# A change to a kernel

A Trainium2 kernel in raw Bass. Each change is traced through the code before it is run; then its result is given, and at the end why.

## The inputs

From the reference program:

~~~python
D_MODEL = 1024
BATCH = 1
SEQ = 256
DEPTH = 1
HEAD_DIM = 64
A_Q_HEADS = 8
A_KV_HEADS = 2
A_WINDOW = 128
B_GROUPS = ((128, 1), (512, 4), (2048, 16))
B_HEADS_PER_GROUP = 8
A_WIDTH = A_Q_HEADS * HEAD_DIM
B_WIDTH = B_HEADS_PER_GROUP * HEAD_DIM
N_BRANCHES = 2
N_BUCKETS = 32
MAX_DISTANCE = 1024
REL_HEADS = A_Q_HEADS + len(B_GROUPS) * B_HEADS_PER_GROUP
PROJ_SIZES = (A_WIDTH, A_KV_HEADS * HEAD_DIM, A_KV_HEADS * HEAD_DIM,
              len(B_GROUPS) * B_WIDTH, len(B_GROUPS) * B_WIDTH, len(B_GROUPS) * B_WIDTH,
              A_WIDTH, B_WIDTH, N_BRANCHES * D_MODEL)
IN_WIDTH = sum(PROJ_SIZES)
EPS = 1e-6
NEG_INF = -1e30
DEPTH_2 = 2
BRANCH_W = D_MODEL // 2
N_BRANCH = 3
NSA_HEADS = 8
NSA_GROUPS = 2
NSA_HPG = NSA_HEADS // NSA_GROUPS
NSA_DH = BRANCH_W // NSA_HEADS
NSA_KV = NSA_GROUPS * NSA_DH
CMP_BLOCK = 32
CMP_STRIDE = 16
CMP_HIDDEN = 2 * NSA_DH
SEL_BLOCK = 64
SEL_TOPK = 8
WINDOW = 512
Q_BLOCK = 128
RET_HEADS = 4
RET_DK = RET_DV // 2
def setup_inputs(seed=0):
    out = dict(first_inputs(seed))
    for name, value in second_inputs(seed + 1).items():
        if name != "x":
            out[name + "_2"] = value
    return out
def setup_inputs(seed=0):
    import zlib
    import numpy as np
    out = dict(_drawn_inputs(seed))
    spreads = {}
    factors = {'norm_gain': 8.0,
     'q_norm_a': 8.0,
     'k_norm_a': 8.0,
     'q_norm_b': 8.0,
     'k_norm_b': 8.0,
     'sink_a': 8.0,
     'b_merge': 8.0,
     'cmp_pe_k_2': 29.328,
     'ret_gn_2': 23.12,
     'conv_b_2': 162.706,
     'conv_ln_b_2': 51.696,
     'rel_table_2': 8.0,
     'norm_mix_2': 8.0,
     'cmp_w1_k_2': 8.0,
     'cmp_w2_k_2': 8.0,
     'cmp_pe_v_2': 8.0,
     'cmp_w1_v_2': 8.0,
     'cmp_w2_v_2': 8.0,
     'conv_w_2': 5.464,
     'conv_ln_g_2': 50.353,
     'norm_mlp_2': 8.0}
    for name, (base, spread) in spreads.items():
        noise = np.random.default_rng([zlib.crc32(name.encode()), seed]).standard_normal(out[name].shape)
        drawn = base * np.exp(spread * noise) if base else spread * noise
        out[name] = jnp.asarray(drawn.astype(out[name].dtype))
    for name, factor in factors.items():
        out[name] = (out[name] * factor).astype(out[name].dtype)
    return out
~~~

## The kernel

This version passes the check below. Parts that the changes do not touch are left out, as marked.

~~~python
from contextlib import ExitStack
import numpy as np
import concourse.bass as bass
from concourse import mybir
F32 = mybir.dt.float32
F32R = mybir.dt.float32r
ALU = mybir.AluOpType
ACT = mybir.ActivationFunctionType
AX = mybir.AxisListType
P = 128
TOKENS, D = 256, 1024
NB = TOKENS // P
KC = D // P
HD = 64
H = 8
HALF = 4 * 512
PAIRS = [0, 4, 1, 5, 2, 6, 3, 7]
SLOTS = 6
HI_SLOTS = 3
# ... lines 20 to 27 left out
TOEP = 3 * P
RUN = 2 * P
A_ROW, B_ROW = 2 * 3 * RUN, 2 * 5 * RUN
ROW = A_ROW + B_ROW + 512
# ... lines 32 to 41 left out
NORMED = ["qa", "kava", "qb0", "qb1", "qb2", "kb0", "kb1", "kb2"]
# ... lines 43 to 45 left out
FIRST_WIDE = ["ga", "gb", "mg0", "mg1", "mg2", "mg3"]
# ... lines 47 to 59 left out
FIRST_HALVES = halves_of(FIRST_PANELS, ())
# ... lines 61 to 63 left out
def transposed(name):
    return [f"{name}{b}" for b in range(NB)]
def by_columns(name):
    return [f"{name}{b}{i}" for i in range(2) for b in range(NB)]
def units_first():
    return [("A", h, 1) for h in PAIRS] + [("B", h, 2) for h in range(H)]
# ... lines 70 to 85 left out
def make_plan(panels, steps, slots, extra):
    steps = list(steps)
    plan = {}
    for p in panels:
        for s in range(KC):
            at = []
# ... lines 92 to 95 left out
            plan[p, s] = at + [(e, 0) for e in extra.get((p, s), [])]
    assert not steps
    return plan
FIRST_PLAN = make_plan(FIRST_WIDE, pair_steps(units_first(), 0), range(KC), {("mg2", 3): ["yA"]})
# ... lines 100 to 107 left out
def plan_tiles(plan, units):
    out = []
    for steps in plan.values():
        for e, u, *g in steps:
            if e == "S":
                out += [score_tile(units[2 * u + i], g[0]) for i in range(2)]
            elif e == "T":
                out += [f"T{units[u][0]}{units[u][1]}{g}" for g in range(units[u][2])]
            elif e in ("R0", "R2"):
                out += [e, f"R{int(e[1]) + 1}"]
            elif e in ("rot", "oR", "cv", "cz", "y", "yA"):
                out += transposed(e)
# ... lines 120 to 128 stand in the diff
def last_half(name, p, halves):
    i = [h for h, _ in halves].index(name)
    return p.startswith("cmpH") or all(q != p for _, q in halves[i + 1:])
def used_before(name, halves):
    i = [h for h, _ in halves].index(name)
# ... lines 134 to 136 left out
class Turns:
    def __init__(self, names, buffers, before=None):
        self.before = before or [0] * buffers
        self.at, count = {}, list(self.before)
        start = sum(self.before)
        for i, n in enumerate(names):
            b = (start + i) % buffers
            self.at[n] = (b, count[b])
            count[b] += 1
        self.after = count
        self.each = [c - b for c, b in zip(count, self.before)]
class Part:
    def __init__(self, tiles, panels, halves, high, names, l):
        self.turns = dict(tile=tiles, panel=panels, half=halves, high=high)
        self.halves = names
        self.l = l
    def turn(self, kind, name):
        t = self.turns[kind]
        b, before = t.at[name]
        return b, before if self.l is None else self.l * t.each[b] + before
# ... lines 157 to 166 left out
def area_map(sizes):
    at, end = {}, 0
    for name, size in sizes:
        at[name] = (end, end + size)
        end += size
    return at, end
AREA_1, END_1 = area_map([
# ... lines 174 to 178 left out
BUCKETS = 32
# ... lines 180 to 184 left out
def within(name, skip, size):
    at = AREA_2[name][0] + skip
# ... lines 187 to 198 left out
LOW_OF_BRANCH = (AREA_2["yc"], AREA_2["brT_lo"], within("L", 0, 1024))
# ... lines 200 to 204 left out
AREA = max(END_1, END_2)
def block_kernel(nc, a, out):
    ctx = ExitStack()
    with ctx:
        def sb(name, *shape):
            return ctx.enter_context(nc.sbuf_tensor(name, [P, *shape], F32))
        def sem(name):
            return ctx.enter_context(nc.semaphore(name))
# ... lines 213 to 216 left out
        ring, ring_lo = both_types("ring", SLOTS + HI_SLOTS, HALF)
        hT_hi = ctx.enter_context(nc.sbuf_tensor("hT_high", [P, KC, TOKENS], F32R))
        hT_lo = ctx.enter_context(nc.sbuf_tensor("hT_low", [P, KC, TOKENS], F32R))
# ... lines 220 to 229 left out
        area, area_r = both_types("area", AREA)
# ... lines 231 to 237 left out
        def head_bias(kind, head, odd):
            at, n = (0, 3) if kind == "A" else (A_ROW, 5)
# ... lines 240 to 245 left out
        def one(name):
            if name == "sga":
                return decay[:, :, :].rearrange("p h t -> p (h t)")
            s, e = AREA_1[name]
            return area[:, s:e]
# ... lines 251 to 253 left out
        def parts(name, at, n):
            s = name[0] + at
            return area_r[:, s:s + n]
# ... lines 257 to 278 left out
        low = stat[:, 223:224]
        rstd_sq = st(232, 2)
        rstd_half = st(234, 2)
        ident_loaded = sem("identity_loaded")
# ... lines 283 to 291 stand in the diff
        par_loaded = sem("layer_parameters_loaded")
        bmerge_loaded = sem("merge_bias_loaded")
        gain_loaded = sem("norm_gain_loaded")
        x_high = sem("operand_high_part_ready")
        En_loaded = sem("layer_bias_loaded")
        E_loaded = [sem(f"head_bias{i}_loaded") for i in range(2)]
        E_used = sem("head_bias_used")
        half_loaded = [sem(f"half{i}_loaded") for i in range(SLOTS)]
        half_used = sem("half_used")
        high_ready = sem("high_part_ready")
# ... lines 302 to 360 left out
        part_1 = Part(TILES_1, PANELS_1, HALVES_1, HIGH_1, FIRST_HALVES, None)
# ... lines 362 to 380 left out
        def width_of(name):
            return 4 * 280 if name.startswith("vsg") else 4 * 256 if name.startswith("kava") else HALF
        def places(part, n):
            if n < len(part.halves):
                name = part.halves[n][0]
                slot, before = part.turn("half", name)
                return name, slot, before, part.turns["high"].at[name][0]
            name = LAYER_HALVES[n - len(part.halves)][0]
            slot, before = HALVES_2.at[name]
            if part.l is not None:
                before = part.l * HALVES_2.each[slot] + (HALVES_2.each[slot] + before)
            return name, slot, before, HIGH_2.at[name][0]
        def past_end(part, n):
            return part.l == LAYERS - 1 and n >= len(part.halves)
        def round_half(act, part, n):
            if past_end(part, n):
                return
            name, slot, before, hi = places(part, n)
            if n >= HI_SLOTS:
# ... lines 400 to 408 stand in the diff
        def round_after(act, part, *used):
            for half in used:
                round_half(act, part, index_of(part, half) + HI_SLOTS)
        def low_half(g, part, n):
            if past_end(part, n):
                return
            name, slot, _, hi = places(part, n)
            w = width_of(name)
            if part.l is None and n == 0:
                g.tensor_tensor(ring_lo[:, slot, 0:w // 2], ring[:, slot, 0:w // 2], ring_lo[:, SLOTS + hi, 0:w // 2], ALU.subtract)\
                 .then_inc(first_low, 1)
                g.wait_ge(high_ready, 1)
                g.tensor_tensor(ring_lo[:, slot, w // 2:w], ring[:, slot, w // 2:w], ring_lo[:, SLOTS + hi, w // 2:w], ALU.subtract)\
                 .then_inc(low_ready, 1)
                return
            g.wait_ge(high_ready, count(part, len(FIRST_HALVES), N_HALVES, n + 1))
            g.tensor_tensor(ring_lo[:, slot, 0:w], ring[:, slot, 0:w], ring_lo[:, SLOTS + hi, 0:w], ALU.subtract).then_inc(low_ready, 1)
        def next_ready(part, i, b):
            return (0 if part.l is None else 4 * (part.l + 1)) + 2 * i + b + 1
        def sorted_columns(t, i, b):
            return t[:, 4 * i:4 * i + 4, :].rearrange("p k (i b s) -> p k b i s", b=NB, s=2)[:, :, b]
        def first_branch_parts(t):
            if t == 0:
                return (parts(AREA_1["qaT"], 0, 1024).rearrange("p (c t) -> p c t", c=4),
                        decay_r[:, :, :])
            return [parts(AREA_1["qbT"], 1024 * i, 1024).rearrange("p (c t) -> p c t", c=4) for i in range(2)]
        def branch_parts(i):
            return [parts(at, skip, 1024).rearrange("p (c t) -> p c t", c=4)
                    for at, skip in ((AREA_2["brT"], 1024 * i), (LOW_OF_BRANCH[i], 0))]
        def hidden_parts():
            return [parts(AREA_2["ffT"], 8192 * i, 8192).rearrange("p (k t) -> p k t", k=32) for i in range(2)]
# ... lines 440 to 443 left out
        def tile_sem(part, name):
            return tile_evicted[part.turn("tile", name)[0]]
        def panel_sem(part, name):
            return panel_evicted[part.turn("panel", name)[0]]
# ... lines 448 to 458 left out
        def normed_out(v, part, i):
# ... lines 460 to 487 left out
            v.sem_inc(y_ready, 1)
# ... lines 489 to 515 left out
                for b in range(NB):
                    to = heads_of_group(y[:, b, :], i)
                    e = v.tensor_tensor(to, to, heads_of_group(yc[:, b, :], i), ALU.add)
                e.then_inc(y_ready, 1)
# ... lines 520 to 531 stand in the diff
                if i >= SLOTS:
                    wait_used(sp, part, part.halves[i - SLOTS][0])
                w = width_of(name)
                sp.dma_start(ring[:, slot, 0:w], source[:, 0:w]).then_inc(half_loaded[slot], 16)
            def load_first(i):
                name = FIRST_HALVES[i][0]
                load_half(part_1, name, a["w_first"][i])
# ... lines 539 to 548 stand in the diff
                load_first(i)
            sp.wait_ge(rows_stored, 16 * 3)
            Es = one("E").rearrange("p (s j) -> p s j", s=2)
            def load_bias(n):
                if n >= 2:
                    sp.wait_ge(E_used, n - 1)
                if n < 4:
                    for i in range(2):
                        for odd in range(2):
                            sp.dma_start(Es[odd:P:2, n % 2, i * TOEP:(i + 1) * TOEP], head_bias("A", n + 4 * i, odd))\
                              .then_inc(E_loaded[n % 2], 16)
                else:
                    for odd in range(2):
                        sp.dma_start(Es[odd:P:2, n % 2, 0:5 * P], head_bias("B", n - 4, odd)).then_inc(E_loaded[n % 2], 16)
            names = [h for h, _ in FIRST_HALVES]
# ... lines 564 to 567 left out
            sp.wait_ge(squares, NB)
            wait_done(sp, tile_done, part_1, "tile", "x11")
            sp.dma_start(x[:, :, :], a["x"].rearrange("(b p) d -> p b d", p=P)).then_inc(x_again, 16)
            used_at = {}
            for slot, steps in enumerate(FIRST_PLAN.values()):
# ... lines 573 to 585 left out
            sp.wait_ge(group_done, 4)
            sp.dma_start(two("En").rearrange("p (h j) -> p h j", h=H), toeplitz()).then_inc(En_loaded, 16)
            sp.dma_start(two("gain"), a["gains"][0].partition_broadcast(P)).then_inc(gain_loaded, 16)
            wait_done(sp, panel_done, part_1, "panel", "br01")
            sp.dma_start(decay[:, :, :], a["decay"]).then_inc(decay_loaded, 16)
            for i in range(SLOTS):
                name = LAYER_HALVES[i][0]
                slot = HALVES_2.at[name][0]
                wait_used(sp, part_1, FIRST_HALVES[len(FIRST_HALVES) - SLOTS + i][0])
                sp.dma_start(ring[:, slot, :], a["w_layers"][i]).then_inc(half_loaded[slot], 16)
            for l in range(LAYERS):
                part = layer(l)
                for i, (name, p) in enumerate(LAYER_HALVES):
                    if i >= SLOTS:
                        load_half(part, name, a["w_layers"][l * N_HALVES + i])
                    if name == "down0/6":
                        sp.wait_ge(squared, l * 8 + 8)
                        sp.dma_start(two("gain"), a["gains"][l + 1].partition_broadcast(P)).then_inc(gain_loaded, 16)
# ... lines 604 to 606 left out
                sp.wait_ge(panel_done[b], before + 1)
                sp.dma_start(par[:, :], a["par"][l + 1]).then_inc(par_loaded, 16)
                for i in range(SLOTS):
                    name = LAYER_HALVES[i][0]
                    slot = HALVES_2.at[name][0]
                    wait_used(sp, part, LAYER_HALVES[len(LAYER_HALVES) - SLOTS + i][0])
                    sp.dma_start(ring[:, slot, :], a["w_layers"][l * N_HALVES + (N_HALVES + i)]).then_inc(half_loaded[slot], 16)
            for b in range(NB):
                sp.wait_ge(result_ready, b + 1)
                sp.dma_start(out.rearrange("(b p) d -> b p d", p=P)[b], tok[:, b, :]).then_inc(stored, 16)
            sp.wait_ge(stored, 32)
            sp.wait_ge(par_loaded, 16 * LAYERS)
            for s in range(SLOTS):
                sp.wait_ge(half_loaded[s], 16 * (HALVES_2.after[s] + (LAYERS - 1) * HALVES_2.each[s]))
        @block.tensor
        def _(pe):
# ... lines 623 to 650 left out
            def rows_out(part, name, of, halves, width=512, plan=None, step=None, ready=None, after={}):
                ps, done = panel_for(part, name)
                for i, half in enumerate(halves):
                    if ready:
                        ready(i)
                    hi, lo = (w[:, 0:4 * width].rearrange("p (k n) -> p k n", k=4) for w in wait_parts(part, half))
# ... lines 657 to 672 left out
            def columns_out(part, name):
                ps, done = panel_for(part, name)
                for i in range(2):
                    hi, lo = (w.rearrange("p (k n) -> p k n", k=KC) for w in wait_parts(part, f"{name}/{i}"))
# ... lines 677 to 683 left out
            def columns_out_by_chunks(part, name, before_last, after):
                ps, done = panel_for(part, name)
                for group in range(2):
                    if group:
                        before_last()
                    for i in range(2):
                        hi, lo = (w.rearrange("p (k n) -> p k n", k=KC) for w in wait_parts(part, f"{name}/{i}"))
# ... lines 691 to 700 left out
            def turn(part, name, source, n=4, rows=P):
                ps, done = tile_for(part, name)
                for i in range(n):
                    mm = pe.transpose(ps[0:rows, i * P:(i + 1) * P], source(i), ident[:, :])
                mm.then_inc(done, 1)
            def turn_columns(part, name, rows, i, ready, base):
                pe.wait_ge(ready, base + (i + 1))
                for b in range(NB):
                    turn(part, f"{name}{b}{i}", lambda c: rows[:, b, (4 * i + c) * P:(4 * i + c + 1) * P])
# ... lines 710 to 712 left out
            def project_merged(part, branch, of, last_chunk, base):
                rows_out(part, branch, of, [f"{branch}/0"], after={2: lambda: turn_columns(part, "m", tok, 0, merged, base)})
# ... lines 715 to 717 left out
            def turn_next(part, i, b):
                pe.wait_ge(h_ready, next_ready(part, i, b))
                turn(part, f"n{b}{i}", lambda c: tok[:, b, (4 * i + c) * P:(4 * i + c + 1) * P])
            def turn_next_at(part, i, at):
                return {at + b: lambda b=b: turn_next(part, i, b) for b in range(NB)}
# ... lines 723 to 728 left out
            part = part_1
            onehot = parts(AREA_1["onehot"], 0, ROW)[0:2 * BUCKETS + 1, :].rearrange("p (t j) -> p t j", t=9)
            tabs = parts(AREA_1["tabs_parts"], 0, 40)[0:2 * BUCKETS + 1, :]
            def keep_clock(n):
# ... lines 733 to 743 stand in the diff
                def product(k, of, w, first=False, last=False):
                    for b in range(NB):
                        mm = pe.matmul(ps[:, b, :], of[:, k, b * P:(b + 1) * P], w[:, k % 4, :], start=first, stop=last)
                    return mm
                for i in range(2):
                    ks = range(4 * i, 4 * i + 4)
                    low, high = (ring_lo[:, s, :].rearrange("p (k n) -> p k n", k=4)
                                 for s in (part.turn("half", f"qa/{i}")[0], SLOTS + part.turn("high", f"qa/{i}")[0]))
                    pe.wait_ge(x_high, 2 * i + NB)
                    if i == 0:
                        pe.wait_ge(first_high, 1)
                    else:
                        pe.wait_ge(high_ready, 2)
                    for k in ks:
# ... lines 758 to 765 stand in the diff
                    if i == 0:
                        pe.wait_ge(first_low, 1)
                    else:
                        pe.wait_ge(low_ready, 2)
                    for k in ks:
                        if k == 2:
                            pe.wait_ge(low_ready, 1)
# ... lines 773 to 782 stand in the diff
                pe.matmul(ps[0:H, :], tabs[:, t * H:(t + 1) * H], onehot[:, i, :], start=True, stop=True).then_inc(done, 1)
            staged = tok[:, :, :].rearrange("p b (s n) -> p b s n", s=2)
            def turn_heads(n):
                p = NORMED[n]
                for b in range(NB):
                    pe.wait_ge(head_normed, NB * n + b + 1)
                    turn(part, f"{p}{b}", lambda c: staged[:, b, n % 2, c * P:(c + 1) * P], n=1 if p == "kava" else 4)
            for n, p in enumerate(FIRST_PANELS[:11]):
                between = {k: lambda i=i: head_bias_row(i) for (q, k), i in BIAS_AT.items() if q == p}
                if p == "qb0":
                    between[5] = lambda: turn_heads(0)
                if p == "qa":
                    first_panel()
                else:
                    rows_out(part, p, of_h, two_halves(p), 256 if p == "kava" else 512, after=between)
                if 2 <= n <= len(NORMED):
                    turn_heads(n - 1)
            qaT, kaT = one("qaT").rearrange("p (c t) -> p c t", c=4), one("kaT")
            qbT = one("qbT").rearrange("p (g c t) -> p g c t", g=3, c=4)
            kbT = one("kbT").rearrange("p (g c t) -> p g c t", g=3, c=4)
            va = one("va").rearrange("p (b n) -> p b n", b=2)
            vb = one("vb").rearrange("p (g b n) -> p g b n", g=3, b=2)
# ... lines 805 to 830 left out
            def open_group(u, base):
                if u % GROUP == 0 and (base is not None or u):
                    pe.wait_ge(group_evicted, u // GROUP if base is None else base + u // GROUP)
# ... lines 834 to 886 left out
            for l in range(LAYERS):
# ... lines 888 to 909 left out
                def compress(i):
                    name, half = (("cmpHk", "w1k"), ("cmpHv", "w1v"))[i]
# ... lines 912 to 971 left out
                def step_layer(e, u, g=0):
                    kind, h, _ = units[u]
# ... lines 974 to 1072 left out
        def _(act):
            def row_squares(b, n):
                return act.activation(tok[:, b, :], x[:, b, :], ACT.Square, accum_out=ss[:, b:b + 1]).then_inc(squares, 1)
            def evict_next(part, i, b):
                ps = tile_of(act, part, f"n{b}{i}")
                act.activation(hT_hi[:, 4 * i:4 * i + 4, b * P:(b + 1) * P], ps[:, :].rearrange("p (c t) -> p c t", c=4),
                               ACT.Copy).then_inc(x_high, 1)
            def finish_next(part):
                for b in range(NB):
                    act.wait_ge(h_ready, next_ready(part, 1, b))
                    if b:
                        act.wait_ge(squares, 2 + 4 * (0 if part.l is None else part.l + 1) + b)
                    act.activation(two("sq")[:, 0:D], x[:, b, :], ACT.Square, accum_out=ss[:, b:b + 1]).then_inc(squares, 1)
# ... lines 1086 to 1095 stand in the diff
            def evict_x(i, b):
                ps = tile_of(act, part, f"x{b}{i}")
                for c in range(4):
# ... lines 1099 to 1116 stand in the diff
            rows_b = rows[:, A_ROW:A_ROW + B_ROW].rearrange("p (s g j) -> p g s j", s=2, g=5)
            def evict_bias_row(t):
                ps = tile_of(act, part, f"bias{t}")
                if t == 8:
                    to, of = rows[:, A_ROW + B_ROW:ROW], ps[0:H, :]
                else:
                    to = rows_a[:, t] if t < 3 else rows_b[:, t - 3]
                    of = ps[0:H, :].rearrange("p (s j) -> p s j", s=2)
                act.activation(to, of, ACT.Copy).then_inc(tile_sem(part, f"bias{t}"), 1)
            def store_bias_rows():
                for last_tile, s, e in ((2, 0, A_ROW), (7, A_ROW, A_ROW + B_ROW), (8, A_ROW + B_ROW, ROW)):
                    for t in range(last_tile - 2, last_tile + 1):
                        b, before = part.turn("tile", f"bias{t}")
                        act.wait_ge(tile_evicted[b], before + 1)
                    act.dma_start(bias_rows[:, s:e], rows[:, s:e]).then_inc(rows_stored, 16)
            squares_of = one("L").rearrange("p (b n) -> p b n", b=4)
            gain = dict(qa=0, kava=1, qb0=2, qb1=2, qb2=2, kb0=3, kb1=3, kb2=3)
            def evict_heads(n):
                p = NORMED[n]
# ... lines 1136 to 1168 left out
            def step_first(e, u, g=0):
# ... lines 1170 to 1176 left out
                elif e == "T":
                    PT = one("PT").rearrange("p (s g j) -> p s g j", s=2, g=2)[:, u % 2]
                    if u >= 2:
                        wait_products(act, part, u - 2)
                    for g in range(n):
                        ps = tile_of(act, part, f"T{kind}{h}{g}")
                        act.activation(PT[:, g, :], ps[:, :], ACT.Copy).then_inc(tile_sem(part, f"T{kind}{h}{g}"), 1)
                elif e == "V" and u + 2 < len(units):
                    exp_first(u + 2)
            for n, p in enumerate(FIRST_PANELS[:17]):
                for s in range(KC):
                    if s == 4:
                        round_after(act, part, f"{p}/0")
                    elif s == 6 and p == "qb0":
                        evict_heads(0)
                    if (p, s) in BIAS_AT:
                        evict_bias_row(BIAS_AT[p, s])
                    for e in FIRST_PLAN.get((p, s), []):
                        step_first(*e)
# ... lines 1196 to 1203 stand in the diff
                        if n >= 1:
                            act.wait_ge(head_sum, NB * (n - 1) + b + 1)
                        act.activation(squares_of[:, b, 0:w], ps[:, b, 0:w], ACT.Square, scale=rstd[:, b:b + 1]).then_inc(head_sq, 1)
                elif p in ("vb0", "vb1", "vb2"):
                    g = int(p[2])
                    to = one("vb").rearrange("p (g b n) -> p g b n", g=3, b=2)
                    for b in range(NB):
                        act.activation(to[:, g, b, :], ps[:, b, :], ACT.Identity, scale=rstd[:, b:b + 1]).then_inc(panel_sem(part, p), 1)
                elif p in ("ga", "gb"):
                    to = one("mgt").rearrange("p (c b n) -> p c b n", c=4, b=2)[:, :, 1, :]
                    for b in range(NB):
                        act.activation(to[:, b + 2 * (p == "gb"), :], ps[:, b, :], ACT.Tanh, scale=rstd_half[:, b:b + 1]).then_inc(gate_tanh, 1)
                else:
                    c = int(p[2])
                    to = one("mgt").rearrange("p (c b n) -> p c b n", c=4, b=2)
                    src = tok[:, :, :].rearrange("p b (s n) -> p b s n", s=2)
                    if c == 0:
                        bg, before = part.turn("panel", "gb")
                        act.wait_ge(panel_evicted[bg], before * 2 + 2)
                    for b in range(NB):
# ... lines 1224 to 1230 stand in the diff
            def evict_merged(part, i):
                for b in range(NB):
                    ps = tile_of(act, part, f"m{b}{i}")
                    if part.l is None:
                        to, of = sorted_columns(hT_hi, i, b), ps[:, :].rearrange("p (c i s) -> p c i s", c=4, s=2)
                    else:
                        to, of = hT_hi[:, 4 * i:4 * i + 4, b * P:(b + 1) * P], ps[:, :].rearrange("p (c t) -> p c t", c=4)
                    act.activation(to, of, ACT.Copy, scale=0.5).then_inc(merged_high, 1)
            round_after(act, part, "br00/0", "br01/0", "br10/0")
            evict_merged(part, 0)
            round_after(act, part, "br11/0")
            evict_merged(part, 1)
            round_after(act, part, "wo0/0", "wo0/1", "wo1/0")
# ... lines 1244 to 1246 left out
            round_after(act, part, "wo1/1")
            for l in range(LAYERS):
                part = layer(l)
                tz = two("tz").rearrange("p (b n) -> p b n", b=2)
                round_after(act, part, "gr/0")
# ... lines 1252 to 1276 left out
                def step_layer(e, u, g=0):
                    kind, h, _ = units[u]
# ... lines 1279 to 1282 left out
                    elif e == "T":
# ... lines 1284 to 1287 left out
                        act.activation(PT, ps[:, 0:3 * P], ACT.Copy).then_inc(tile_sem(part, f"T{kind}{h}0"), 1)
# ... lines 1289 to 1319 left out
                    elif e == "PcT":
                        ps = tile_of(act, part, "PcT")
                        act.activation(two("PcT"), ps[:, :], ACT.Copy).then_inc(tile_sem(part, "PcT"), 1)
                    elif e == "y":
                        for b in range(NB):
                            ps = tile_of(act, part, f"y{b}")
                            act.activation(branch_parts(0)[0][:, :, b * P:(b + 1) * P], ps[:, :].rearrange("p (c t) -> p c t", c=4),
                                           ACT.Copy, scale=0.5).then_inc(y_high, 1)
# ... lines 1328 to 1376 left out
                for i in range(FF_PANELS):
                    round_after(act, part, f"ff{i}/0")
                    act.wait_ge(squares_full, l * 8 + (i + 1))
                    act.activation(hidden_parts()[0][:, 4 * i:4 * i + 4, :], sq[:, i % 2, :].rearrange("p (k t) -> p k t", k=4),
                                   ACT.Copy).then_inc(squares_high, 1)
# ... lines 1382 to 1394 left out
        def _(v):
            part = part_1
            v.memset(one("tabs")[2 * BUCKETS:2 * BUCKETS + 1, :], 1.0).then_inc(pad_ready, 1)
# ... lines 1398 to 1407 left out
            def bias_table_parts():
                whole, split = one("tabs"), parts(AREA_1["tabs_parts"], 0, 40)
                first_copy, second_copy, mask = slice(0, BUCKETS), slice(BUCKETS, 2 * BUCKETS), slice(2 * BUCKETS, 2 * BUCKETS + 1)
                v.wait_ge(table_loaded, 16 * 4)
                v.tensor_copy(split[first_copy, :], whole[first_copy, :]).then_inc(table_parts, 1)
                v.tensor_copy(split[mask, :], whole[mask, :]).then_inc(table_parts, 1)
                v.tensor_copy(split[second_copy, :], whole[second_copy, :])
                v.drain()
                v.tensor_tensor(split[second_copy, :], whole[second_copy, :], split[second_copy, :], ALU.subtract).then_inc(table_parts, 1)
            lows = [0]
            def lows_to(part, half):
                until = index_of(part, half) + HI_SLOTS + 1
                for n in range(lows[0], until):
                    low_half(v, part, n)
                lows[0] = until
# ... lines 1423 to 1433 left out
            def outputs_low(part, name, to, scale, base):
                for b in range(NB):
                    ps = tile_of(v, part, f"{name}{b}")
                    v.wait_ge(y_high, base + (b + 1))
                    bs = slice(b * P, (b + 1) * P)
                    v.scalar_tensor_tensor(to[1][:, :, bs], ps[:, :].rearrange("p (c t) -> p c t", c=4), scale,
                                           to[0][:, :, bs], ALU.mult, ALU.subtract).then_inc(tile_sem(part, f"{name}{b}"), 1)
            def low_tile(part, name, i, b, scale):
                ps = tile_of(v, part, f"{name}{b}{i}")
                ks, bs = slice(4 * i, 4 * i + 4), slice(b * P, (b + 1) * P)
                if part.l is None:
                    lo, of, hi = sorted_columns(hT_lo, i, b), ps[:, :].rearrange("p (c i s) -> p c i s", c=4, s=2), sorted_columns(hT_hi, i, b)
                else:
                    lo, of, hi = hT_lo[:, ks, bs], ps[:, :].rearrange("p (c t) -> p c t", c=4), hT_hi[:, ks, bs]
                v.scalar_tensor_tensor(lo, of, scale, hi, ALU.mult, ALU.subtract).then_inc(tile_sem(part, f"{name}{b}{i}"), 1)
# ... lines 1449 to 1452 left out
            def first_low_tile(i, b):
                v.wait_ge(x_high, 2 * i + b + 1)
                ps = tile_of(v, part, f"x{b}{i}")
                bs = slice(b * P, (b + 1) * P)
                for c in range(4):
                    k = 4 * i + c
# ... lines 1459 to 1476 stand in the diff
            squares_of = one("L").rearrange("p (b n) -> p b n", b=4)
            staged = tok[:, :, :].rearrange("p b (s n) -> p b s n", s=2)
            units = units_first()
            Es = one("E").rearrange("p (s j) -> p s j", s=2)
            def bias_of(u):
                return u // 2 if u < H else u - 4
            def logits_group(u, g):
                kind, h, n = units[u]
                L = one("L").rearrange("p (s b j) -> p s b j", s=2, b=2)[:, u % 2]
# ... lines 1486 to 1493 left out
                for b in range(NB):
                    init = first[:, 12 + h:13 + h] if kind == "A" else low
                    if g == 0:
                        at = backwards(P * (1 - b), TOKENS, end=TOEP * (1 + (u % 2 if kind == "A" else 0)))
                    else:
                        at = backwards(0, TOKENS, end=5 * P)
# ... lines 1500 to 1510 left out
                if kind == "B" or u % 2 == 1:
                    v.sem_inc(E_used, 1)
# ... lines 1513 to 1521 left out
            for n, p in enumerate(FIRST_PANELS[:17]):
                for s in range(KC):
                    if s == 2 and n >= 1:
                        lows_to(part, f"{FIRST_PANELS[n - 1]}/1")
                    elif s == 6:
# ... lines 1527 to 1532 stand in the diff
                        v.wait_ge(head_sq, NB * n + b + 1)
                        if n >= 1:
# ... lines 1535 to 1542 stand in the diff
                        if n >= 2:
                            tile_of(v, part, f"{NORMED[n - 2]}{b}")
                        e = v.scalar_tensor_tensor(staged[:, b, n % 2, 0:nh * HD].rearrange("p (h d) -> p h d", d=HD),
                                                   ps[:, b, 0:nh * HD].rearrange("p (h d) -> p h d", d=HD), rstd[:, b:b + 1],
                                                   hr[:, b, 0:nh].unsqueeze(2).broadcast_to([P, nh, HD]), ALU.mult, ALU.mult)
                        e.then_inc(head_normed, 1)
                        if p == "kava":
                            va = one("va").rearrange("p (b n) -> p b n", b=2)
                            v.tensor_scalar(va[:, b, :], ps[:, b, P:2 * P], rstd[:, b:b + 1], None, ALU.mult)\
                             .then_inc(panel_sem(part, p), 1)
                    if p != "kava":
                        for b in range(NB):
                            v.wait_ge(head_normed, NB * n + b + 1)
                            v.sem_inc(panel_sem(part, p), 1)
                elif p in ("ga", "gb"):
                    ps = panel_of(v, part, p)
                    i = int(p == "gb")
                    t = one("mgt").rearrange("p (c b n) -> p c b n", c=4, b=2)[:, :, 1, :]
                    to = one("sga" if p == "ga" else "sgb").rearrange("p (b n) -> p b n", b=2)
# ... lines 1562 to 1565 left out
                elif p.startswith("mg"):
# ... lines 1567 to 1579 left out
                    for b in range(NB):
                        v.wait_ge(merge_sum, NB * c + b + 1)
                        v.sem_inc(panel_sem(part, p), 1)
            def merge(part, branches, mgt, base, last_branch=None):
                for i in range(branches):
                    for c in range(2):
                        ps = panel_of(v, part, f"br{i}{c}")
                        cs = slice(c * 512, (c + 1) * 512)
# ... lines 1588 to 1606 left out
            def add_columns(part, name, c, scale=None, split=False, ready=None):
                ps = panel_of(v, part, name)
                cs = slice(c * 512, (c + 1) * 512)
                for b in range(NB):
                    if scale is None:
                        v.tensor_tensor(x[:, b, cs], x[:, b, cs], ps[:, b, :], ALU.add).then_inc(panel_sem(part, name), 1)
# ... lines 1613 to 1621 left out
            def gain_columns(part, c, b):
                cs = slice(c * 512, (c + 1) * 512)
                v.tensor_tensor(tok[:, b, cs], x[:, b, cs], two("gain")[:, cs], ALU.mult).then_inc(h_ready, 1)
# ... lines 1625 to 1632 left out
            def next_columns(part, name, c, scale=None):
                add_columns(part, name, c, scale, split=c == 1)
                if c == 0:
                    v.wait_ge(gain_loaded, 16 * (1 if part.l is None else part.l + 2))
# ... lines 1637 to 1659 left out
            for l in range(LAYERS):
# ... lines 1661 to 1759 left out
                def logits_layer(u):
                    kind, h, _ = units[u]
                    mx = mxs[u % 2]
                    L = two("L").rearrange("p (s j) -> p s j", s=2)[:, u % 2]
                    if u >= 2:
                        k2, h2, _ = units[u - 2]
                        tile_of(v, part, f"T{k2}{h2}0")
                        v.sem_inc(taken, 1)
# ... lines 1768 to 1770 left out
                    v.sem_inc(taken, 1)
# ... lines 1772 to 1865 left out
                def step_layer(e, u, g=0):
# ... lines 1867 to 1869 left out
                    elif e in ("T", "V"):
# ... lines 1871 to 1874 left out
                        if j == TAPS - 1:
                            v.sem_inc(conv_ready, 1)
# ... lines 1877 to 1894 left out
                    elif e == "oR":
                        for b in range(NB):
                            ps = tile_of(v, part, f"oR{b}")
                            hi, lo = branch_parts(1)
# ... lines 1899 to 1908 left out
                    elif e == "cv":
# ... lines 1910 to 1917 left out
                        for b in range(NB):
                            v.tensor_scalar(staged[:, b, 1, :], pss[b][:, :], cna[:, b, 0:1], crs[:, b:b + 1], ALU.subtract, ALU.mult)
                            v.drain().then_inc(tile_sem(part, f"cv{b}"), 1)
                            v.sem_inc(conv_normed, 1)
# ... lines 1922 to 1936 left out
                def conv_branch():
# ... lines 1938 to 1940 left out
                    hi, lo = parts(AREA_2["brT"], 2048, 1024), parts(LOW_OF_BRANCH[2], 0, 1024)
                    v.tensor_copy(hi, two("z"))
                    v.drain()
                    v.tensor_tensor(lo, two("z"), hi, ALU.subtract).then_inc(branch_ready, 1)
# ... lines 1945 to 1963 left out
                hi, lo = hidden_parts()
# ... lines 1965 to 1984 left out
                for i in range(FF_PANELS - 1):
                    lows_to(part, f"down0/{i}")
                update = next_columns if l < LAYERS - 1 else add_columns
                update(part, "down0", 0, rstd_sq)
                for i in (FF_PANELS - 1, FF_PANELS, FF_PANELS + 1):
                    lows_to(part, f"down{i // FF_PANELS}/{i % FF_PANELS}")
                if l < LAYERS - 1:
                    next_low(part, 0)
                for i in range(2, FF_PANELS - 1):
                    lows_to(part, f"down1/{i}")
# ... lines 1995 to 1997 left out
                lows_to(part, f"down1/{FF_PANELS - 1}")
# ... lines 1999 to 2003 left out
        @block.gpsimd
        def _(g):
            def inverse_root(to, of, scale, out_sem, shape_power):
                g.sem_inc(taken, 1)
# ... lines 2008 to 2015 stand in the diff
            g.wait_ge(rstd_root, 1)
            g.tensor_scalar(rstd_half, rstd, 0.5, None, ALU.mult).then_inc(rstd_ready, 1)
            for n, p in enumerate(NORMED):
                nh = 2 if p == "kava" else 8
# ... lines 2020 to 2074 left out
def rope_table():
    half = HD // 2
# ... lines 2077 to 2090 left out
def pack(inputs):
# ... lines 2092 to 2101 left out
    for c in range(2):
        cs = slice(512 * c, 512 * c + 512)
# ... lines 2104 to 2106 left out
    w_first = np.stack([pad_half(halves[p][int(n.split("/")[1])]) for n, p in FIRST_HALVES])
    w_layers, par = [], []
    for l in range(LAYERS):
        w = f["w_in_2"][l]
        at = dict(kc=512, vc=640, ks=768, vs=896, kw=1024, vw=1152)
# ... lines 2112 to 2119 left out
        for c in range(2):
            cs = slice(512 * c, 512 * c + 512)
# ... lines 2122 to 2143 left out
    return dict(
        x=f["x"][0], w_first=w_first, w_layers=np.stack(w_layers), par=np.stack(par),
        first=np.concatenate([by_partition(f["norm_gain"][0]), gains, np.tile(f["sink_a"][0:1], (P, 1))], 1),
        rel_bias=f["rel_bias"], rel_table=f["rel_table_2"], b_merge=f["b_merge"][0].reshape(-1),
# ... lines 2148 to 2162 left out
~~~

## The check

Each version is built for the chip and then run in the instruction-level simulator with its race detector on. The run must end, and the outputs must be finite and agree with the reference within bounds. A version can fail by a data race, a semaphore race, a deadlock, NaN or inf, wrong values, a read of memory that it has not written, or a refusal by the build. The simulator fills memory that was never written with NaN and refuses most reads of bytes that still belong to an earlier tile. The race detector takes semaphore waits and drains, with what follows from them, as order. Queue order serves between TensorE's matmuls and transposes, except in the row-tile case below; on another engine it does not order a compute instruction's write after an earlier compute instruction's read, whatever the distance. It also counts as data races, when nothing orders them, two engines on one PSUM bank and 32-partition quadrant, reads included; two matmuls from different row tiles of one tiling mode into one bank and quadrant; and two Pool instructions in which different Q7 cores both read or both write the same 16 partitions, the cores being counted from each operand's start partition. A wait on an engine's compute instruction covers its earlier compute instructions. Most reads of SBUF or PSUM bytes last written under another tensor's name are refused, padding included.

## Change 1, to the kernel above

~~~diff
--- before.py
+++ after.py
@@ -120,9 +120,9 @@
             elif e not in ("V", "ro0", "ro1"):
                 out.append(e)
     return out
-BIAS_AT = {("kava", 6): 0, ("kava", 7): 1, **{("qb0", k): k + 2 for k in range(5)}, ("qb0", 6): 7, ("qb0", 7): 8}
-FIRST_TILES = (by_columns("x") + [f"bias{i}" for i in range(7)] + transposed("qa") + ["bias7", "bias8"]
-               + [t for p in NORMED[1:] for t in transposed(p)] + plan_tiles(FIRST_PLAN, units_first())
+BIAS_AT = {**{("qb0", k): k - 2 for k in (2, 3, 4)}, ("qb0", 6): 3, ("qb0", 7): 4, **{("qb1", k): k + 5 for k in range(4)}}
+FIRST_TILES = (by_columns("x") + [f"bias{i}" for i in range(3)] + transposed("qa") + [f"bias{i}" for i in range(3, 5)]
+               + transposed("kava") + [f"bias{i}" for i in range(5, 9)] + [t for p in NORMED[2:] for t in transposed(p)] + plan_tiles(FIRST_PLAN, units_first())
                + transposed("yB") + by_columns("m") + by_columns("n"))
 LAYER_TILES = (["rs"] + plan_tiles(LAYER_PLAN, units_layer())
                + by_columns("m") + by_columns("z") + by_columns("n"))
@@ -283,9 +283,11 @@
         first_loaded = sem("first_gains_loaded")
         table_loaded = sem("bias_tables_loaded")
         onehot_loaded = sem("bucket_rows_loaded")
+        onehot_rounded = sem("bucket_rows_rounded")
         table_parts = sem("bias_table_parts_ready")
         rope_loaded = sem("rotation_loaded")
-        x_loaded = [[sem(f"columns{i}_of_x{b}_loaded") for b in range(NB)] for i in range(2)]
+        x_loaded = [sem(f"x{b}_loaded") for b in range(NB)]
+        first_half_loaded = sem("first_chunks_of_weights_loaded")
         x_again = sem("x_in_natural_order_loaded")
         first_high = sem("high_part_of_first_chunks_ready")
         first_low = sem("low_part_of_first_chunks_ready")
@@ -400,9 +402,6 @@
                 wait_used(act, part, part.halves[n - HI_SLOTS][0])
             act.wait_ge(half_loaded[slot], before * 16 + 16)
             w = width_of(name)
-            if part.l is None and n == 0:
-                act.activation(ring_lo[:, SLOTS + hi, w // 2:w], ring[:, slot, w // 2:w], ACT.Copy).then_inc(high_ready, 1)
-                return
             act.activation(ring_lo[:, SLOTS + hi, 0:w], ring[:, slot, 0:w], ACT.Copy).then_inc(high_ready, 1)
         def index_of(part, half):
             return [h for h, _ in part.halves].index(half)
@@ -520,12 +519,9 @@
         @block.sync
         def _(sp):
             sorted_x = a["x"].rearrange("(i b s) d -> b i s d", b=NB, s=2)
-            def load_x(i):
-                for b in range(NB):
-                    cs = slice(i * 512, (i + 1) * 512)
-                    sp.dma_start(x[:, b, cs], sorted_x[b][:, :, cs]).then_inc(x_loaded[i][b], 16)
             sp.dma_start(first[:, :], a["first"]).then_inc(first_loaded, 16)
-            load_x(0)
+            sp.dma_start(x[:, 0, :], sorted_x[0]).then_inc(x_loaded[0], 16)
+            sp.dma_start(x[:, 1, :], sorted_x[1]).then_inc(x_loaded[1], 16)
             def load_half(part, name, source):
                 i = [h for h, _ in part.halves].index(name)
                 slot = part.turn("half", name)[0]
@@ -539,10 +535,18 @@
                 if name == "mg0/0":
                     sp.dma_start(one("mgt").rearrange("p (c b n) -> p c b n", c=4, b=2)[:, :, 0, :],
                                  a["b_merge"].rearrange("(c n) -> c n", c=4).partition_broadcast(P)).then_inc(bmerge_loaded, 16)
-            load_first(0)
-            load_x(1)
-            for i in range(1, SLOTS):
+            slot = part_1.turn("half", "qa/0")[0]
+            sp.dma_start(ring[:, slot, 0:HALF // 2], a["w_first"][0][:, 0:HALF // 2]).then_inc(first_half_loaded, 16)
+            sp.dma_start(ring[:, slot, HALF // 2:HALF], a["w_first"][0][:, HALF // 2:HALF]).then_inc(half_loaded[slot], 16)
+            for i in range(1, 4):
                 load_first(i)
+            sp.dma_start(one("onehot")[0:2 * BUCKETS + 1, :], a["onehot"]).then_inc(onehot_loaded, 16)
+            for i in range(4, SLOTS):
+                load_first(i)
+            for copy in range(2):
+                tabs = one("tabs")[BUCKETS * copy:BUCKETS * (copy + 1), :]
+                sp.dma_start(tabs[:, 0:32], a["rel_bias"]).then_inc(table_loaded, 16)
+                sp.dma_start(tabs[:, 32:40], a["rel_table"]).then_inc(table_loaded, 16)
             sp.dma_start(rope[:, :, :, :], a["rope"]).then_inc(rope_loaded, 16)
             sp.dma_start(par[:, :], a["par"][0]).then_inc(par_loaded, 16)
             for i in range(SLOTS, 20):
@@ -733,11 +737,11 @@
                 for _ in range(n):
                     pe.matmul(tile[TILES - 1][:, 0:TOKENS], tok[:, 0, 0:P], tok[:, 0, 0:TOKENS], start=True, stop=True)
             pe.wait_ge(pad_ready, PADS)
-            keep_clock(4)
+            keep_clock(2)
             pe.wait_ge(ident_loaded, 16)
             def turn_x(i):
                 for b in range(NB):
-                    pe.wait_ge(x_loaded[i][b], 16)
+                    pe.wait_ge(x_loaded[b], 16)
                     turn(part, f"x{b}{i}", lambda c: x[:, b, (4 * i + c) * P:(4 * i + c + 1) * P])
             def first_panel():
                 ps, done = panel_for(part, "qa")
@@ -758,8 +762,6 @@
                         if k == 2:
                             pe.wait_ge(high_ready, 1)
                         product(k, hT_hi, high, first=k == 0)
-                    if i == 0:
-                        turn_x(1)
                     columns_ready(part, "x", i)
                     for k in ks:
                         product(k, hT_lo, high)
@@ -773,10 +775,11 @@
                         mm = product(k, hT_hi, low, last=k == KC - 1)
                     mm.then_inc(half_used if i == 0 else done, 1)
             turn_x(0)
-            keep_clock(6)
+            keep_clock(2)
+            turn_x(1)
             def head_bias_row(i):
                 if i == 0:
-                    pe.wait_ge(onehot_loaded, 16)
+                    pe.wait_ge(onehot_rounded, 2)
                     pe.wait_ge(table_parts, 3)
                 t = (0, 0, 0, 1, 1, 1, 2, 3, 4)[i]
                 ps, done = tile_for(part, f"bias{i}")
@@ -1086,10 +1089,6 @@
                     evict_next(part, 1, b)
             part = part_1
             act.dma_start(ident[:, :], a["ident"]).then_inc(ident_loaded, 16)
-            for copy in range(2):
-                tabs = one("tabs")[BUCKETS * copy:BUCKETS * (copy + 1), :]
-                act.dma_start(tabs[:, 0:32], a["rel_bias"]).then_inc(table_loaded, 16)
-                act.dma_start(tabs[:, 32:40], a["rel_table"]).then_inc(table_loaded, 16)
             act.wait_ge(pad_ready, PADS)
             act.activation(brs[:, 0, 0:1], zero, ACT.Identity)
             act.wait_ge(first_loaded, 16)
@@ -1099,18 +1098,19 @@
                     k = 4 * i + c
                     e = act.activation(hT_hi[:, k, b * P:(b + 1) * P], ps[:, c * P:(c + 1) * P], ACT.Identity, scale=first[:, k:k + 1])
                 e.then_inc(x_high, 1)
+            for i in range(2):
+                for b in range(NB):
+                    evict_x(i, b)
+            for n in range(1, HI_SLOTS):
+                round_half(act, part, n)
             for b in range(NB):
-                evict_x(0, b)
-            round_half(act, part, 0)
-            for b in range(NB):
-                evict_x(1, b)
-            round_half(act, part, 1)
-            for b in range(NB):
+                act.wait_ge(x_loaded[b], 16)
+                row_squares(b, b)
+            def round_bucket_rows():
+                act.wait_ge(onehot_loaded, 16)
                 for i in range(2):
-                    act.wait_ge(x_loaded[i][b], 16)
-                row_squares(b, b)
-            for n in range(2, HI_SLOTS):
-                round_half(act, part, n)
+                    of = slice(AREA_1["onehot"][0] + i * ROW // 2, AREA_1["onehot"][0] + (i + 1) * ROW // 2)
+                    act.activation(area_r[0:2 * BUCKETS + 1, of], area[0:2 * BUCKETS + 1, of], ACT.Copy).then_inc(onehot_rounded, 1)
             start = AREA_1["L"][0] + 1024
             rows = area[0:H, start:start + ROW]
             rows_a = rows[:, 0:A_ROW].rearrange("p (s g j) -> p g s j", s=2, g=3)
@@ -1196,8 +1196,10 @@
                 ps = panel_of(act, part, p)
                 if n == 0:
                     act.wait_ge(rstd_ready, 1)
-                elif n == 2:
+                elif n == 3:
                     store_bias_rows()
+                if n == 0:
+                    round_after(act, part, "qa/1")
                 if n < len(NORMED):
                     for b in range(NB):
                         w = P if p == "kava" else 512
@@ -1224,7 +1226,10 @@
                         act.wait_ge(merge_sum, NB * c + NB)
                         act.activation(to[:, c, b, :], src[:, b, c % 2, :], ACT.Tanh, scale=0.5)\
                            .then_inc(merge_tanh, 1)
-                round_after(act, part, f"{p}/1")
+                if n == 0:
+                    round_bucket_rows()
+                else:
+                    round_after(act, part, f"{p}/1")
                 if 2 <= n <= len(NORMED):
                     evict_heads(n - 1)
             evict_outputs(1)
@@ -1459,18 +1464,19 @@
                     e = v.scalar_tensor_tensor(hT_lo[:, k, bs], ps[:, c * P:(c + 1) * P], first[:, k:k + 1], hT_hi[:, k, bs],
                                                ALU.mult, ALU.subtract)
                 e.then_inc(tile_sem(part, f"x{b}{i}"), 1)
+            name, slot, _, hi = places(part, 0)
+            def first_rounded(i):
+                at = slice(i * HALF // 2, (i + 1) * HALF // 2)
+                v.wait_ge(half_loaded[slot] if i else first_half_loaded, 16)
+                v.tensor_copy(ring_lo[:, SLOTS + hi, at], ring[:, slot, at]).then_inc(high_ready if i else first_high, 1)
             first_low_tile(0, 0)
-            name, slot, before, hi = places(part, 0)
-            v.wait_ge(half_loaded[slot], 16)
-            v.tensor_copy(ring_lo[:, SLOTS + hi, 0:HALF // 2], ring[:, slot, 0:HALF // 2])
-            v.drain().then_inc(first_high, 1)
+            for i in range(2):
+                first_rounded(i)
             first_low_tile(0, 1)
             low_half(v, part, 0)
             for b in range(NB):
                 first_low_tile(1, b)
-            low_half(v, part, 1)
-            bias_table_parts()
-            for n in range(2, HI_SLOTS):
+            for n in range(1, HI_SLOTS):
                 low_half(v, part, n)
             v.wait_ge(rstd_ready, 1)
             lows[0] = HI_SLOTS
@@ -1527,6 +1533,10 @@
                         lows_to(part, f"{p}/0")
                     for e in FIRST_PLAN.get((p, s), []):
                         step_first(*e)
+                if n == 0:
+                    lows_to(part, "qa/1")
+                elif n == 1:
+                    bias_table_parts()
                 if n < len(NORMED):
                     nh = 2 if p == "kava" else 8
                     for b in range(NB):
@@ -1535,8 +1545,6 @@
                             v.wait_ge(head_rstd, n)
                         v.tensor_reduce(hs[:, b, 0:nh], squares_of[:, b, 0:nh * HD].rearrange("p (h d) -> p h d", d=HD),
                                         AX.X, ALU.add).then_inc(head_sum, 1)
-                    if n == 0:
-                        lows_to(part, "qa/1")
                     ps = panel_of(v, part, p)
                     v.wait_ge(head_rstd, n + 1)
                     for b in range(NB):
@@ -2008,8 +2016,6 @@
                 g.tensor_scalar(to, of, scale, EPS, ALU.mult, ALU.add)
                 g.drain()
                 g.tensor_tensor(to, to, shape_power, ALU.pow).then_inc(out_sem, 1)
-            g.wait_ge(half_loaded[0], 16)
-            g.dma_start(parts(AREA_1["onehot"], 0, ROW)[0:2 * BUCKETS + 1, :], a["onehot"]).then_inc(onehot_loaded, 16)
             g.wait_ge(pad_ready, PADS)
             g.wait_ge(squares, 2)
             inverse_root(rstd, ss, 1.0 / D, rstd_root, half_power[:, 0:2])
~~~

### Trace

1. Hunks in diff order.
- `BIAS_AT`, `FIRST_TILES`: the nine bias tiles move from kava/qb0 to qb0/qb1.
- Semaphores: `onehot_rounded` and `first_half_loaded` are new; `x_loaded` goes from four to two.
- `round_half`: the special case for half 0, second part, goes.
- SP: x is loaded by whole rows; half 0 comes in two DMAs (`first_half_loaded`, then `half_loaded[slot]`); the onehot and table loads move to SP.
- PE: `keep_clock` counts change; `turn_x(1)` moves before the first panel; bias row 0 waits `onehot_rounded` 2.
- ScalarE: table DMAs go; four `evict_x`, then halves 1 and 2, then the squares; `round_bucket_rows` is new; `store_bias_rows` moves to n == 3; `round_after` for qa/1 moves up.
- VectorE: `first_rounded` copies both parts of half 0 and increments `first_high` and `high_ready`; `bias_table_parts` moves to n == 1.
- Pool: the onehot DMA and its wait go.

2. Bias order. PE in qb0 runs bias0, 1, 2 at k = 2, 3, 4, then `turn_heads(0)` at k = 5, then bias3 and 4 at 6 and 7. After qb0 (n = 2) `turn_heads(1)` gives kava. In qb1, k = 0..3 gives bias5..8. `FIRST_TILES` lists bias0-2, qa, bias3-4, kava, bias5-8: the same. ScalarE at (qb0, 6) calls `evict_heads(0)` before `evict_bias_row(3)`, and `evict_heads(1)` at the end of n = 2. `store_bias_rows` at n = 3 follows the step loop of qb1, so all nine rows have been evicted by then. This closes.

3. Semaphore totals of the loads. Half 0 adds 16 to `first_half_loaded` and 16 to `half_loaded[slot]`, so later waits of `before * 16 + 16` keep their values. Each x block is one DMA of 16, and both `turn_x` and `row_squares` wait 16. The four table DMAs still total 64, the value of `16 * 4`. One onehot DMA gives 16. These close.

4. Do bucket rows lose their rounding when loaded by SP? `ROW` = 1536 + 2560 + 512 = 4608; the halves are 2304 each. SP writes `one("onehot")` through `area`; ScalarE waits `onehot_loaded` 16, reads `area[0:65, of]` and writes the same bytes through `area_r`; two increments meet PE's wait of 2. Source and destination coincide element by element in one instruction. Dtypes on the DMA are not cast, which suits an SP-issued one. Closed by `pe.wait_ge(onehot_rounded, 2)`.

5. Could `row_squares` overwrite `tok` while `keep_clock` reads `tok[:, 0, ...]`? Both `keep_clock(2)` calls precede `turn_x(1)` on PE. ScalarE's `evict_x(1, b)` takes tiles x01 and x11 before `row_squares`; a wait on a PE instruction covers its earlier ones. This closes.

6. First half on VectorE. `first_rounded(0)` waits `first_half_loaded` 16, writes columns 0:1024 of the high slot and increments `first_high`. `first_rounded(1)` waits `half_loaded[slot]` 16, writes columns 1024:2048 and increments `high_ready`. The drain has gone, but the increments are attached to the copies, so they fire on completion; this is the Trainium skill's PSUM page rule on attaching the increment to the producing instruction. The increment itself is sound.

7. Who else increments `high_ready`? ScalarE does, in `round_half`: `act.activation(ring_lo[:, SLOTS + hi, 0:w], ...).then_inc(high_ready, 1)`. Formerly half 0's second part was also ScalarE's, so the value n + 1 meant that halves 0..n were rounded, in one engine's order. Now value 1 belongs to VectorE, and halves 1, 2 and so on to ScalarE.

8. Is ScalarE's increment for half 1 ordered after VectorE's for half 0? ScalarE runs `evict_x(0,0)`, `(0,1)`, `(1,0)`, `(1,1)`, each waiting only for PE's transposes, then `round_half(part, 1)`. For n = 1, `n >= HI_SLOTS` (3) is false, so no use is awaited; the one wait is `half_loaded` of half 1's slot. That is a DMA on another slot; it does not imply that VectorE has rounded half 0. VectorE meanwhile must do `first_low_tile(0, 0)` and the first copy before `first_rounded(1)`. Could PE's transposes order them through reuse of a tile? PE reaches `turn_x(1)` after `turn_x(0)`; x00, x10, x01, x11 are the first four entries of the turns. The value of `TILES` is left out. Even were an early tile reused, its release by VectorE comes from `first_low_tile(0, 0)`, which precedes `first_rounded(1)`. The next release, from `first_low_tile(0, 1)`, would follow the copy; it could be needed by turn_x(1) only if there were at most two tile buffers.

9. With two or fewer buffers, would the order hold? PE's x11 would wait the eviction of x10, which is after `first_rounded(1)`, and ScalarE's half 1 would follow. But `keep_clock` writes `tile[TILES - 1]` with no wait between `turn_x(0)` and `turn_x(1)`; with two buffers that would overwrite x10 before its eviction, a conflict in itself. So with that reading the version fails too, and with more buffers the increments are unordered.

10. Which waits suffer? PE in `first_panel`, i = 0: `if k == 2: pe.wait_ge(high_ready, 1)`, before reading columns 1024:2048 of the high part. The first increment may be VectorE's (half 0) or ScalarE's (half 1). If ScalarE's comes first, PE reads the second part while VectorE may still be writing it. In `low_half(v, part, 0)`, `g.wait_ge(high_ready, 1)` is equally ambiguous and no longer proves that VectorE's own copy is complete. In `low_half(v, part, 1)` the wait is for 2, which VectorE's own plus half 1 or halves 1 and 2 can meet.

11. Does a later wait hide this? PE's wait of 1 is the first on this semaphore; nothing printed before it waits on VectorE's second copy, since `first_high` covers only the first. `low_ready` waits come after. It does not close: different increments can meet the same wait.

12. Remaining places. `lows_to("qa/1")` runs halves 3 and 4; ScalarE rounds 3 after qa/0 and 4 in the moved `round_after`, so nothing cycles. The next call at s = 2 of kava covers an empty range. `bias_table_parts` at n = 1 finishes before PE needs it in qb0. `rows` begins at L + 1024, while the squares of b = 0, 1 use 0:1024. These close.

13. Forecast. One fault ranks first: `high_ready` is incremented by two unordered engines while waits use it as a running count. It is met at the first panel's `k == 2` or VectorE's `low_half(v, part, 0)`. The data races on `ring_lo` follow from the ambiguous wait, so the semaphore race should be the first report; a plain data race is the next likely form.

Verdict before the run: it fails with a semaphore race (chance of passing: 6 in 100).

### Result

The version failed with a data race.

~~~text
RaceCondition: Single-core race (core 0)
READ(ring_parts_49) without proper synchronization with prior op WRITE(ring_parts_49) which is DVE instruction #13, but this READ is only synchronized with DVE instructions through #5.
Prior Instruction I-9108 : DVE TensorCopy wait:S[first_chunks_of_weights_loaded]>=16 out=[dt.float32r@ring_parts_49_set+12288:[[18432, 128], [1, 1024]]] in=[dt.float32@ring_set:[[18432, 128], [1, 1024]]]  update:S[high_part_of_first_chunks_ready]++1
Current Instruction I-9117 : DVE TensorTensor out=[dt.float32r@ring_parts_49_set:[[18432, 128], [1, 1024]]] in=[dt.float32@ring_set:[[18432, 128], [1, 1024]], dt.float32r@ring_parts_49_set+12288:[[18432, 128], [1, 1024]]] op=AluOpType.subtract  update:S[low_part_of_first_chunks_ready]++1
~~~

## Trying a fix

DVE's subtract in `low_half(v, part, 0)` (I-9117) reads columns 0:1024 of the high slot, written by `first_rounded(0)`'s copy (I-9108, DVE instruction #13). DVE is synchronized with itself only through #5: the wait on `high_ready` stands after this subtract. The change removed `v.drain()`, which ordered the two; queue order does not. A repair must make DVE wait for the copy; `first_high` already marks its completion, without a drain. The same wait frees the ring bytes that the subtract overwrites. The second half relies on `high_ready` 1, which ScalarE's half 1 can supply (steps 8 and 10). ScalarE must therefore wait for VectorE's increment before rounding half 1; one wait there mends PE's and VectorE's running counts together.

~~~diff
--- before.py
+++ after.py
@@ -415,4 +415,5 @@
             w = width_of(name)
             if part.l is None and n == 0:
+                g.wait_ge(first_high, 1)
                 g.tensor_tensor(ring_lo[:, slot, 0:w // 2], ring[:, slot, 0:w // 2], ring_lo[:, SLOTS + hi, 0:w // 2], ALU.subtract)\
                  .then_inc(first_low, 1)
@@ -1102,4 +1103,5 @@
                 for b in range(NB):
                     evict_x(i, b)
+            act.wait_ge(high_ready, 1)
             for n in range(1, HI_SLOTS):
                 round_half(act, part, n)
~~~

`first_high` reaches 1 only when the first copy completes, so the first subtract is ordered. Every ScalarE increment of `high_ready` now follows VectorE's, so the waits for 1 and 2 have one meaning. No total changes, and no cycle arises: VectorE's copies need only the loads and the first x tile, which ScalarE has evicted before its new wait. The remaining risk is a hidden fault in left-out lines, chiefly the moved bias rows. Chance of passing: 83 in 100.

The patched version passed the check.

The pass confirms that both waits together satisfy the check; it does not test either alone, and no chip ran the patched version. The wait on `first_high` orders the reported pair, and for that pair it only quiets the check. "A repair must make DVE wait" is too narrow: a drain between copy and subtract would order them too. "ScalarE must therefore wait" is too narrow as well: VectorE's second copy could be counted on a semaphore of its own, with the waits on `high_ready` adjusted. `act.wait_ge(high_ready, 1)` gives up rounding half 1 before VectorE has rounded half 0.

## Why change 1 failed

The check's rule decides: it takes waits and drains as order, and a VectorE read after a write needs one. `v.drain().then_inc(first_high, 1)` used to supply it; an increment on the copy informs only those who wait for it or for what follows from it.

On the chip, the Trainium skill's VectorE page measured stale reads between consecutive operations, gone with one intervening operation. Here the second copy and four `scalar_tensor_tensor` instructions intervene.

On a chip. Only the checker objects to this; by the code and the pages no harm to the result on a chip follows (not run).

The trace in hindsight. Step 6 fell short. It noted "The drain has gone" and closed with "The increment itself is sound", testing only the signal to other engines. It did not ask what the drain ordered within VectorE. Step 10 then visited `low_half(v, part, 0)` but took up only its `g.wait_ge(high_ready, 1)`, not the subtract printed just above.

Step 12 is false on one count. At s == 6 of qa, `lows_to(part, f"{p}/0")` has already taken half 3, so the call for qa/1 takes half 4 alone. The forecast does not rest on this.

Step 13's claim that the races on `ring_lo` follow from the ambiguous wait is false for the reported pair, which has no wait of its own. Its forecast that a semaphore race would be the first report, repeated in the verdict, was wrong as well: the report is a plain data race, on a pair that the trace did not name.

The ambiguity of steps 7 to 10 is visible in the code, but the failing run did not report it. The patched version lacks it: ScalarE's increments of `high_ready` are ordered after VectorE's, so they are ordered after the increment that a wait for 1 counts.

To carry over. When a VectorE drain is replaced by an increment on the producing instruction, look for later VectorE reads of that output, and for later VectorE writes over its output or its input. For the check, a wait that covers the producing instruction, or a drain, must stand before each read of the output and each write over it, and before most writes over the input; one can serve several.
